# A change to a kernel

A Trainium2 kernel in raw Bass. Each change is traced through the code before it is run; then its result is given, and at the end why.

## The inputs

From the reference program:

~~~python
D_MODEL = 1024
BATCH = 1
SEQ = 256
DEPTH = 1
N_META = 16
DN_HEADS = 4
DN_HEAD_DIM = 128
DN_WIDTH = DN_HEADS * DN_HEAD_DIM
DN_CONV = 4
DN_CHUNK = 64
SB_HEADS = 8
SB_HEAD_DIM = 64
SB_WIDTH = SB_HEADS * SB_HEAD_DIM
SB_BLOCK = 128
N_BRANCH = 2
IN_COLS = 4 * DN_WIDTH + 2 * DN_HEADS + 3 * SB_WIDTH + N_BRANCH * D_MODEL
SPLIT_POINTS = [3 * DN_WIDTH, 4 * DN_WIDTH, 4 * DN_WIDTH + DN_HEADS, 4 * DN_WIDTH + 2 * DN_HEADS,
                4 * DN_WIDTH + 2 * DN_HEADS + 3 * SB_WIDTH]
COL_DN_V0 = 2 * DN_WIDTH
COL_SB_V0 = 4 * DN_WIDTH + 2 * DN_HEADS + 2 * SB_WIDTH
N_GROUPS = 4
EXPERTS_PER_GROUP = 8
TOP_K_IN_GROUP = 2
EXPERT_FF = 256
DEEPNORM_ALPHA = (2.0 * DEPTH) ** 0.25
DEEPNORM_BETA = (8.0 * DEPTH) ** -0.25
LN_EPS = 1e-5
RMS_EPS = 1e-6
DEPTH_2 = 2
N_MIXERS = 3
N_HEADS = 8
HEAD_DIM = D_MODEL // N_HEADS
ROT_DIM = HEAD_DIM // 4
ROPE_THETA = 500000.0
MOBA_BLOCK = 256
MOBA_TOPK = 3
Q_CHUNK = 16
POOL_WINDOWS = (2, 4, 8, 16)
CONV_WIDTH = 3
def setup_inputs(seed=0):
    out = dict(first_inputs(seed))
    for name, value in second_inputs(seed + 1).items():
        if name != "x":
            out[name + "_2"] = value
    return out
def setup_inputs(seed=0):
    import zlib
    import numpy as np
    out = dict(_drawn_inputs(seed))
    spreads = {}
    factors = {'b_gate': 8.0,
     'dn_norm_g': 7.009,
     'router_group_b': 8.0,
     'router_expert_b': 8.0,
     'norm_mix_2': 4.647,
     'norm_final_2': 22.976,
     'norm_mlp_2': 7.479,
     'pool_scale_2': 8.0}
    for name, (base, spread) in spreads.items():
        noise = np.random.default_rng([zlib.crc32(name.encode()), seed]).standard_normal(out[name].shape)
        drawn = base * np.exp(spread * noise) if base else spread * noise
        out[name] = __import__('jax').numpy.asarray(drawn.astype(out[name].dtype))
    for name, factor in factors.items():
        out[name] = (out[name] * factor).astype(out[name].dtype)
    return out
~~~

## The kernel

This version passes the check below. Parts that the changes do not touch are left out, as marked.

~~~python
import math
import numpy as np
import concourse.bass as bass
from concourse import mybir
F32 = mybir.dt.float32
F32R = mybir.dt.float32r
I32 = mybir.dt.int32
ALU = mybir.AluOpType
ACT = mybir.ActivationFunctionType
AX = mybir.AxisListType
P = 128
D = 1024
KD = D // P
SEQ = 256
NT = SEQ // P
META = 16
# ... lines 17 to 29 left out
CAP = 32
QUADS = NG * NE * CAP // P
PAIR = 2 * P
# ... lines 33 to 55 left out
def const_layout():
    at, out = 0, {}
# ... lines 58 to 61 left out
def shape_constants():
    lay, width = const_layout()
# ... lines 64 to 92 left out
def build(nc, t):
    lay, const_w = const_layout()
    mm, tr = nc.tensor.matmul, nc.tensor.transpose
    act = nc.scalar.activation
    tt, ts, stt = nc.vector.tensor_tensor, nc.vector.tensor_scalar, nc.vector.scalar_tensor_tensor
# ... lines 98 to 106 left out
    def S(name):
        if name not in named:
            named[name] = nc.alloc_semaphore(name)
        return named[name]
# ... lines 111 to 117 left out
    B = [nc.alloc_psum_tensor(f"bank{i}", [P, 512], F32)[:, :] for i in range(8)]
    ring = sb("ring", [P, SLOTS, UNIT])
    cst = sb("cst", [P, const_w])
    params = sb("params", [P, 4, D])
    X0 = sb("X0", [P, NT, D])
    X1 = sb("X1", [P, 2 * NT, D])
# ... lines 124 to 126 left out
    mv = sb("mv", [P, 3, 2])
# ... lines 128 to 135 left out
    def sm(cols):
        a = taken["small"]
        taken["small"] += cols
        assert taken["small"] <= 480
        return small[:, a:a + cols]
    def C(name, rows=P, cols=None):
        a, w = lay[name]
        return cst[0:rows, a:a + (cols or w)]
    def cube(ap, c):
        return ap.rearrange("p (c i) -> p c i", c=c)
# ... lines 146 to 193 left out
    sel = cube(reg(NT * PAIR), NT)
# ... lines 195 to 206 left out
    sl, sl2, oh1, oh2, e8, cmb, both = [cube(reg(2 * NE), 2) for _ in range(7)]
    picked, member, weight = [reg(2 * 32).rearrange("p (t g e) -> p t g e", t=2, g=NG) for _ in range(3)]
    outside, rank, tmp = [cube(reg(2 * 32), 2) for _ in range(3)]
    counts, over, pick = reg(32), reg(32), reg(32)
# ... lines 211 to 241 left out
    slot_g, slot_b = sm(KD), sm(KD)
    first_const = P + sum(SMALL.values())
    dng = sb("dng", [P, P])
    alog, dtb = sm(DN_H), sm(DN_H)
    ba = cube(sm(24), 3)
    be, ge, gt, gu = cube(sm(12), 3), cube(sm(12), 3), cube(sm(12), 3), cube(sm(12), 3)
    G, BE, DEC, ED, KF, CD, NBE, DL = [sm(NM) for _ in range(8)]
# ... lines 249 to 257 stand in the diff
        return w[k0 * P:(k0 + nk) * P, c0:c0 + nc_].rearrange("(k p) n -> p k n", p=P)
    def wide(w, c0, n=512, nk=KD, k0=0):
# ... lines 260 to 278 left out
    SPILLED = QUADS
# ... lines 280 to 314 left out
    def total(s_, main, per, c):
        return c if s_ is None else s_ * per + (main + c)
# ... lines 317 to 320 left out
    def up_count(s_, q):
        return total(s_, FIRST, MOE_UNITS, moe_unit(s_, q) + (4 if q < SPILLED else 1))
    def down_count(s_, q):
        return up_count(s_, q) + (2 if q < SPILLED else 1)
    def gather_index(s_, p, b):
        if s_ is not None:
            return 4 * p + b
        return b if p == 0 else 4 * p + 6 + b
# ... lines 329 to 334 stand in the diff
        unit(wide(t["attn_w_qkv_2"][0], 512 * i), "qkv", 2 * i + 2)
    for i in range(2):
# ... lines 337 to 375 left out
    def halves(name, n):
        return C(name).unsqueeze(1).broadcast_to([P, n, HW])
# ... lines 378 to 380 left out
        return PARTS if lv < META_LEVELS else PARTS[0:2]
    def inverse_count(lv, i=-1):
# ... lines 383 to 388 stand in the diff
    @block.sync
    def _(sp):
        def load(u, wait=True):
            if u >= SLOTS and wait:
                sp.wait_ge(S(freed[u - SLOTS][0]), freed[u - SLOTS][1])
            for a, k, src in units[u]:
                n = src.shape[2]
                sp.dma_start(slot(u)[:, a:a + k * n].rearrange("p (k n) -> p k n", k=k), src).then_inc(S(f"landed{u % SLOTS}"), 16)
        sp.dma_start(cst[:, 0:first_const], t["consts"][:, 0:first_const]).then_inc(S("cst_in"), 16)
        for i in range(NT):
            sp.dma_start(X0[:, i, :], t["x"][0, i * P:(i + 1) * P, :]).then_inc(S(f"x{i}_in"), 16)
        sp.dma_start(xmeta[:, :], t["meta_tokens"]).then_inc(S("meta_in"), 16)
        load(0)
        load(1)
        sp.dma_start(cst[:, first_const:], t["consts"][:, first_const:]).then_inc(S("squares_in"), 16)
        for u in range(2, U_TWO):
            load(u)
        def moe_load(s_, j, loads):
            if s_ is not None:
                sp.wait_ge(S("moe_unit"), total(s_, FIRST, MOE_UNITS, max(0, j - MOE_SLOTS + 1)))
            elif j >= MOE_SLOTS + 2:
                sp.wait_ge(S("moe_unit"), j - MOE_SLOTS + 1)
            elif j < 2:
                sp.wait_ge(S("mixed"), 4)
            elif j in (6, 7, 8):
                sp.wait_ge(S("mix_psum"), 4)
            elif j == 9:
                sp.wait_ge(S("permuted"), NT)
                sp.wait_ge(S("four_psum"), 8)
            else:
                of = U_TWO - 4 + (2, 3, 4, 5).index(j)
                sp.wait_ge(S(freed[of][0]), freed[of][1])
            for a, src in loads:
                sp.dma_start(moe_slot(s_, j)[:, a // HALF_U, a % HALF_U:a % HALF_U + src.shape[1]], src).then_inc(S(f"moe_in{moe_at(s_, j)}"), 16)
        for j in FIRST_USE:
            moe_load(None, j, moe_loads(j // 6, j % 6))
        for q in ORDER:
            if q == SPILLED:
                sp.wait_ge(S("over_made"), 1)
# ... lines 428 to 432 left out
        with sp.If(flag):
            with sp.Fori(0, PASSES - 1) as s_:
# ... lines 435 to 437 left out
            sp.wait_ge(S("moe_unit"), MOE_UNITS * PASSES + 2)
        for u in range(U_TWO, len(units)):
# ... lines 440 to 449 stand in the diff
            pool.dma_start(dst, src.partition_broadcast(P)).then_inc(S(name), 16)
# ... lines 451 to 467 left out
        line = Line(pool, "pool_line")
# ... lines 469 to 482 left out
        for what, name in ((SP, "sp_made"), (Z, "w_made")):
            pool.wait_ge(S(name), 1 if what is SP else 2)
# ... lines 485 to 498 left out
    def _(pe):
        def keep_going(n, bank=7):
# ... lines 501 to 510 left out
        def turned(b):
            pe.wait_ge(S("turned_act" if b % 2 == 0 else "turned_dve"), (13 if b % 2 == 0 else 9) + b // 2)
        pe.wait_ge(S("cst_in"), 16)
        for _ in range(14):
# ... lines 515 to 521 stand in the diff
            if k >= 4:
                pe.wait_ge(S("xT_act" if k % 2 == 0 else "xT_dve"), k // 2 - 1)
            for src, r, col in [(xmeta[:, :], META, 0), (X0[:, 0, :], P, META), (X0[:, 1, :], P, META + P)]:
# ... lines 525 to 531 left out
                pe.wait_ge(S("gate_out"), n - 3 - GATE0)
        def two_parts(u):
# ... lines 534 to 542 stand in the diff
                    if p_ == 2 and c == 0:
                        pe.wait_ge(S("split_lo"), 2 * u)
# ... lines 545 to 581 left out
        pe.wait_ge(S("wba_in"), 16)
        for i, (a, r) in enumerate([xblk(0), xblk(1), (0, META)]):
# ... lines 584 to 591 stand in the diff
        pe.wait_ge(S("proj_out"), N_FM)
        for c in range(8):
# ... lines 594 to 596 left out
            mm(SSQ_BANK[c % 4][:, 0:L], C("ones"), sq[:, c, :], start=True, stop=True).then_inc(S("ssq_psum"), 1)
# ... lines 598 to 608 left out
        mm(B[5][:, 32:104], C("ones"), row_sums, start=True, stop=True).then_inc(S("dec_psum"), 1)
        pe.wait_ge(S("g_made"), 2)
        pe.wait_ge(S("ba_out"), 3)
# ... lines 612 to 840 left out
        for u in (13, 14):
            for part in range(2):
                h = 2 * (u - 11) + part
                weights_split(h, "split_hi")
                for p_, i in [(p_, i) for p_ in range(3) for i in range(NT)] if part == 0 else [(p_, i) for i in range(NT) for p_ in range(3)]:
                    if p_ == 2 and i == 0:
                        weights_split(h, "split_lo")
                    for kk in range(4):
                        k = 4 * part + kk
                        if u == 13 and p_ < 2 and i == 0 and k % 2 == 0:
                            pe.wait_ge(S(("turned_act", "turned_dve")[p_]), k // 2 + 1)
# ... lines 852 to 858 left out
        for i in range(NT):
            pe.wait_ge(S("res"), i + 1)
# ... lines 861 to 864 left out
        for i in range(NT):
            for k in range(KD):
                if k % 4 == 0:
                    pe.wait_ge(S("xT_act"), 5 + 2 * i + k // 4 + 1)
# ... lines 869 to 882 stand in the diff
        mm(B[4][:, 32:64], C("strict"), of(1), start=True, stop=False)
# ... lines 884 to 896 stand in the diff
                for kk in range(2):
                    at = kk * PAIR + first
                    for i in range(NT):
# ... lines 900 to 906 stand in the diff
                    for i in range(NT):
                        last = mm(B[6 + n][:, c * P:(c + 1) * P], xhatP[:, i, 4 * n + c, :], sel_spill[:, i, :], start=(i == 0), stop=(i == NT - 1))
                last.then_inc(S("xs_psum"), 1)
        def moe_landed(s_, j):
            m = moe_at(s_, j)
            if m >= MOE_SLOTS:
                return pe.wait_ge(S(f"moe_in{m}"), 32)
# ... lines 914 to 919 stand in the diff
            w_ = [moe_slot(s_, j + e).rearrange("p b (k n) -> p b k n", k=KD) for e in range(4)]
            for k in range(KD):
                if q % 2 == 0 and k % 2 == 0:
                    gathered(s_, gather_index(s_, q // 2, k // 2))
                if q == 1 and s_ is None and k % 2 == 0:
                    gathered(None, SECOND + k // 2)
# ... lines 926 to 929 left out
        def up_spill():
# ... lines 931 to 933 left out
            gathered(None, SPILL_AT)
            gathered(None, SPILL_AT + 1)
# ... lines 936 to 938 left out
        def turn_hidden(s_, q):
# ... lines 940 to 946 stand in the diff
            last.then_inc(S("hT_psum"), 1)
        def down_quad(s_, q):
# ... lines 949 to 953 left out
            for half in range(2):
                for k in range(2):
                    for e in range(4):
                        at = slice(CAP * e, CAP * (e + 1))
                        last = mm(B[6 + half][at, :], hTs[:, k * P + CAP * e:k * P + CAP * (e + 1)], w_[e][:, k * D + half * 512:k * D + (half + 1) * 512], start=(k == 0), stop=(k == 1))
            last.then_inc(S("moe_unit"), 2)
        def down_spill():
            pe.wait_ge(S("hT_out"), nth(None, SPILLED))
# ... lines 962 to 977 left out
        def experts(s_, order):
# ... lines 979 to 983 left out
            for n, q in enumerate(order):
# ... lines 985 to 991 left out
                if q == SPILLED:
                    up_spill()
                else:
                    up_quad(s_, q)
# ... lines 996 to 1011 stand in the diff
                if q == SPILLED:
# ... lines 1013 to 1027 left out
        def attention():
# ... lines 1029 to 1118 left out
            for b in range(2):
                pe.wait_ge(S("turned_act"), 8 + b + 1)
# ... lines 1121 to 1125 left out
            for n in range(4):
                half = n % 2
                pe.wait_ge(S("split_hi"), SPLIT0 + 12 + 2 * half + 2)
                for b in (2, 3):
                    pe.wait_ge(S("turned_act"), 8 + b + 1)
# ... lines 1131 to 1181 left out
        def from_first(c):
            at, x_ = (c % 2) * SEQ, X1[:, 0, c * P:(c + 1) * P]
            mm(B[4 + c // 2][:, at:at + P], x_, bands[:, c // 2, 0, :], start=True, stop=True)
            mm(B[4 + c // 2][:, at + P:at + SEQ], x_, bands[:, c // 2, 2, :], start=True, stop=False)
        def from_second(c):
            at = (c % 2) * SEQ
# ... lines 1188 to 1205 left out
    def _(sc):
        line = Line(sc, "act_line")
        def four_copies(call):
            for b in (0, 2):
                sc.wait_ge(S("four_psum"), 4 * call + b + 1)
                act(xT[:, 2 * b:2 * b + 2, 0:SEQ], cube(B[4 + b], 2), ACT.Copy).then_inc(S("turned_act"), 1)
# ... lines 1212 to 1214 left out
        for at, n, src in ((12 * CONV, 1, t["ln_emb_g"]), (12 * CONV + KD, 1, t["ln_emb_b"]), (0, 0, t["dn_conv_w"][0]), (12 * CONV + 2 * KD, 2, t["norm_mix_2"]),
# ... lines 1216 to 1218 left out
            sc.dma_start(cwr[at:at + rows_.shape[0], :], rows_).then_inc(S("cw_in"), 16)
        sc.wait_ge(S("cst_in"), 16)
        def warm_sqrt():
            act(warm, C("one"), ACT.Sqrt)
        def deviation(n, cols, eps="eps5"):
            sc.wait_ge(S("var"), n)
# ... lines 1225 to 1230 stand in the diff
            act(xT[:, k, :], B[4 + k % 4][:, 0:L], ACT.Identity, scale=by_feature["emb_g"][:, k:k + 1], bias=by_feature["emb_b"][:, k:k + 1]).then_inc(S("xT_act"), 1)
        def first_split(u):
# ... lines 1233 to 1255 left out
        sc.wait_ge(S("ba_out"), 3)
        act(be, ba[:, :, 0:DN_H], ACT.Exp, scale=-1.0).then_inc(S("be_exp"), 1)
        sc.wait_ge(S("ga_abs"), 1)
        line(act(gt, gt, ACT.Exp, scale=-1.0))
        act(gt, gt, ACT.Ln, bias=C("one")).then_inc(S("ga_ln"), 1)
        sc.wait_ge(S("dn_small_in"), 48)
        act(alog, alog, ACT.Exp).then_inc(S("ga_ln"), 1)
        for c in range(8):
            sc.wait_ge(S("proj"), N_DN + c + 1)
            act(sbT[:, c, :], B[(N_DN + c) % 4][:, 0:L], ACT.Copy, scale=(SB_D ** -0.5 if c < 4 else 1.0)).then_inc(S("proj_out"), 1)
            if c in (3, 7):
                first_split(c // 4 + 5)
        for c in range(8):
            sc.wait_ge(S("ssq_psum"), c + 1)
            act(sq[:, c, :], SSQ_BANK[c % 4][:, 0:L], ACT.Ln, bias=C("eps6")).then_inc(S("ssq_ln"), 1)
        for c in range(8):
            sc.wait_ge(S("ssq_ln"), c + 1)
            act(sq[:, c, :], sq[:, c, :], ACT.Exp, scale=-0.5).then_inc(S("rnorm"), 1)
# ... lines 1274 to 1291 left out
        act(vb[:, 8, :], B[5][:, P:2 * P], ACT.Copy, scale=BE[:, 8:9]).then_inc(S("chunk_act"), 1)
# ... lines 1293 to 1312 left out
        for g in range(4):
            sc.wait_ge(S("z_psum"), g + 7)
            act(ZM[:, 2 * g:2 * g + 2, :], cube(B[(7, 0, 1, 2)[g]][0:META, :], 2), ACT.Copy).then_inc(S("zm_out"), 1)
        for i in range(NT):
# ... lines 1317 to 1319 left out
            root(4, ssq[:, 4 * i:4 * i + 4], rsd[:, 4 * i:4 * i + 4], 1.0 / 128, C("eps6")).then_inc(S("o_rstd"), 1)
# ... lines 1321 to 1324 left out
        for f, kw in ((ACT.Abs, {}), (ACT.Exp, {"scale": -1.0}), (ACT.Ln, {"bias": None})):
# ... lines 1326 to 1329 left out
            if f is ACT.Ln:
                act(SP[0:META, 3072:5120], srm, f, **km).then_inc(S("sp_ln"), 1)
# ... lines 1332 to 1360 left out
        act(Z[0:META, 3072:5120], Z[0:META, 3072:5120], ACT.Exp).then_inc(S("w_made"), 1)
# ... lines 1362 to 1369 left out
        for b in range(4):
            sc.wait_ge(S("four_psum"), b + 1)
            act(xTH[:, 2 * b:2 * b + 2, 0:SEQ], cube(B[4 + b], 2), ACT.Copy).then_inc(S("turned_act"), 1)
# ... lines 1373 to 1375 left out
        for i in range(NT):
            for b in range(2):
# ... lines 1378 to 1384 stand in the diff
        for b in range(4):
            sc.wait_ge(S("four_psum"), 4 + b + 1)
            for k in (2 * b, 2 * b + 1):
                last = act(xs[:, k, :], B[4 + b][:, (k % 2) * SEQ:(k % 2 + 1) * SEQ], ACT.Identity, scale=by_feature["ln1_g"][:, k:k + 1], bias=by_feature["ln1_b"][:, k:k + 1])
            last.then_inc(S("turned_act"), 1)
        sc.wait_ge(S("router_dve"), 2)
        act(gd, gd, ACT.Exp).then_inc(S("router_act"), 1)
        sc.wait_ge(S("router_dve"), 4)
        act(w2, w2, ACT.Exp).then_inc(S("router_act"), 1)
        def gathered(s_, n, dst, bk, k0, apart, first=0):
            sc.wait_ge(S("xs_psum"), total(s_, GATHERS, 4 * NG, n + 1))
            for j in range(dst.shape[1]):
                k, at, w = k0 + j, j * apart + first, dst.shape[2]
                last = act(dst[:, j, :], bk[:, at:at + w], ACT.Identity, scale=slot_g[:, k:k + 1], bias=slot_b[:, k:k + 1])
            last.then_inc(S("xs_act"), 1)
        def gather(s_, p, first=0, width=PAIR, shift=0):
            for b in (0, 2):
                gathered(s_, shift + gather_index(s_, p, b), xs[:, 2 * b:2 * b + 2, first:first + width], B[(5, 6, 7, 5)[b]], 2 * b, PAIR, first)
        def quad(s_, q):
            sc.wait_ge(S("moe_unit"), up_count(s_, q))
            act(sg, B[4][:, 0:FF], ACT.Silu).then_inc(S("sg_made"), 1)
            if q == QUADS - 1:
# ... lines 1407 to 1412 stand in the diff
            sc.wait_ge(S("hT_psum"), nth(s_, q))
# ... lines 1414 to 1416 left out
        def experts(s_, order):
            if s_ is None:
# ... lines 1419 to 1442 left out
        def turned_hi(call, scale, shift=None):
# ... lines 1444 to 1453 left out
        def mean_square(r, i, ready, count):
            sc.wait_ge(S(ready), count)
            return act(X1[:, i, :], X0[:, i, :], ACT.Square, accum_out=sq2[:, 2 * r + i:2 * r + i + 1])
        def deviation2(r, i, ready, count):
            line(mean_square(r, i, ready, count))
            act(std2[:, 2 * r + i:2 * r + i + 1], sq2[:, 2 * r + i:2 * r + i + 1], ACT.Sqrt, scale=1.0 / D, bias=C("eps6")).then_inc(S("std2"), 1)
        def att_o_hi(n):
            u, half = U_TWO + 6 + n // 2, slice((n % 2) * HALF_U, (n % 2 + 1) * HALF_U)
# ... lines 1462 to 1469 stand in the diff
        sc.wait_ge(S("affine2"), 1)
# ... lines 1471 to 1473 left out
        for i in range(NT):
            deviation2(0, i, "stream_made", 3 + i)
        sc.wait_ge(S("inv2"), 1)
        for n in range(12):
# ... lines 1478 to 1480 left out
            act(dst, B[n % 4], ACT.Copy, scale=inv2[:, i:i + 1]).then_inc(S("qkv_out"), 1)
# ... lines 1482 to 1488 left out
        for h in range(AT_H):
            sc.wait_ge(S("max_made"), h + 1)
            act(sc_[:, h, 0:P], B[h % 4][:, 0:P], ACT.Exp, scale=AT_D ** -0.5, bias=mxs[:, 0, h:h + 1], accum_out=sums[:, 0, h:h + 1])
            act(sc_[:, h, P:3 * P], B[h % 4][:, P:3 * P], ACT.Exp, scale=AT_D ** -0.5, bias=mxs[:, 1, h:h + 1], accum_out=sums[:, 1, h:h + 1]).then_inc(S("p_made"), 1)
        for b in range(4):
            sc.wait_ge(S("four_psum"), 8 + b + 1)
            act(xTH[:, 2 * b:2 * b + 2, 0:SEQ], cube(B[4 + b], 2), ACT.Copy).then_inc(S("turned_act"), 1)
# ... lines 1496 to 1498 left out
        def split_hi(m, q, jj=0, first=None):
# ... lines 1500 to 1504 left out
            else:
                sc.wait_ge(S(first[0]), first[1])
            hi_halves(u, q)
        def mlp(m):
            turned_hi(1 + m, by_feature[f"mlp{m}"])
            for i in range(NT):
                mean_square(1 + 2 * m, i, "res", NT + 4 * m + i + 1).then_inc(S("ms"), 1)
# ... lines 1512 to 1532 left out
        split_hi(1, 0, first=("mlp_down", 7))
        for i in range(NT):
            deviation2(2, i, "res", 5 + i)
        for g in (0, 2):
            sc.wait_ge(S("four_psum"), 12 + g + 1)
            for c in (2 * g, 2 * g + 1):
                last = act(xT[:, c, 0:SEQ], B[4 + g][:, (c % 2) * SEQ:(c % 2 + 1) * SEQ], ACT.Copy, scale=by_feature["mix1"][:, c:c + 1])
# ... lines 1540 to 1547 stand in the diff
        def four_copies(call):
            for b in (1, 3):
                dve.wait_ge(S("four_psum"), 4 * call + b + 1)
                nc.vector.tensor_copy(xT[:, 2 * b:2 * b + 2, 0:SEQ], cube(B[4 + b], 2)).then_inc(S("turned_dve"), 1)
        def moments(i, x, r):
            for j in range(2):
                line(nc.vector.bn_stats(stats[0:r, i, j, :], x[:, j * 512:(j + 1) * 512]))
            nc.vector.bn_aggr(mv[0:r, i, :], stats[0:r, i, :, :].rearrange("p a b -> p (a b)")).then_inc(S("var"), 1)
        def inverse_root(name, count, x, scale, eps, root, out, r=P, n=1):
            v, e = newton[0:r, 0:n], newton[0:r, 3:3 + n]
            line(ts(v, x, scale, eps, ALU.mult, ALU.add))
            dve.wait_ge(S(name), count)
            line(nc.vector.reciprocal(out, root))
            line(tt(e, out, out, ALU.mult))
            line(tt(e, e, v, ALU.mult))
            line(ts(e, e, -0.5, 1.5, ALU.mult, ALU.add))
            line(tt(out, out, e, ALU.mult))
        def inverse(n, cols, eps=LN_EPS):
            inverse_root("std", n, mv[:, cols, 1], 1.0, eps, lnv[:, cols], rst[:, cols], P, cols.stop - cols.start)
        def hat(out, x, i, r=P):
            return ts(out, x, mv[0:r, i, 0:1], rst[0:r, i:i + 1], ALU.subtract, ALU.mult)
        def inverse_rms(count, cols):
            inverse_root("std2", count, sq2[:, cols], 1.0 / D, RMS_EPS, std2[:, cols], inv2[:, cols], P, cols.stop - cols.start)
        def scaled(out, i, r, b):
            return stt(out, out, rst[0:r, i:i + 1], params[0:r, b, :], ALU.mult, ALU.add)
        line(nc.vector.memset(flat(mv), 0.0))
        tiles = [(X0[:, 0, :], P, "x0_in", 1), (X0[:, 1, :], P, "x1_in", 2), (xmeta[:, :], META, "meta_in", 0)]
        for x, r, sem, i in tiles:
            dve.wait_ge(S(sem), 16)
            moments(i, x, r)
# ... lines 1578 to 1585 stand in the diff
        for k in range(1, KD, 2):
            dve.wait_ge(S("xT_psum"), k + 1)
            ts(xT[:, k, :], B[4 + k % 4][:, 0:L], by_feature["emb_g"][:, k:k + 1], by_feature["emb_b"][:, k:k + 1], ALU.mult, ALU.add).then_inc(S("xT_dve"), 1)
        def first_low(u):
            for i in range(2):
                half = slice(i * HALF_U, (i + 1) * HALF_U)
# ... lines 1592 to 1608 left out
        dve.wait_ge(S("ba_psum"), 2)
        nc.vector.tensor_copy(ba[:, 0:2, :], cube(B[4][:, 0:16], 2)).then_inc(S("ba_out"), 1)
        nc.vector.tensor_copy(ba[0:META, 2, :], B[4][0:META, 16:24]).then_inc(S("ba_out"), 1)
        dve.wait_ge(S("ba_psum"), 3)
        nc.vector.tensor_copy(ba[:, 2, :], B[4][:, 32:40]).then_inc(S("ba_out"), 1)
        dve.wait_ge(S("ba_out"), 3)
        dve.wait_ge(S("dn_small_in"), 48)
        line(tt(gu, ba[:, :, DN_H:2 * DN_H], dtb.unsqueeze(1).broadcast_to([P, 3, DN_H]), ALU.add))
        stt(gt, gu, -1.0, gu, ALU.mult, ALU.max).then_inc(S("ga_abs"), 1)
# ... lines 1618 to 1628 left out
        dve.nop().then_inc(S("g_made"), 1)
# ... lines 1630 to 1641 left out
        for c in range(8):
            dve.wait_ge(S("rnorm"), c + 1)
            stt(conv_out[:, c, :], conv_out[:, c, :], (128 ** -0.5 if c < 4 else 1.0), sq[:, c, :], ALU.mult, ALU.mult).then_inc(S("normed"), 1)
# ... lines 1645 to 1671 left out
        ts(kdec[:, 8, :], B[5][:, 0:P], KF[:, 8:9], None, ALU.mult).then_inc(S("chunk_dve"), 1)
# ... lines 1673 to 1704 left out
        for i in range(NT):
            dve.wait_ge(S("inv_xax"), inverse_count(INNER, i))
            ts(XIT[upper_, PARTS[i], lower_], cube(XAX_BANK[i][upper_, 0:4 * HW], 4), -1.0, None, ALU.mult).then_inc(S("inv_step"), 1)
# ... lines 1708 to 1738 left out
        def gate(n):
            u, i = n // 2, n % 2
            cols = slice((u % 2) * 512, (u % 2 + 1) * 512)
            dve.wait_ge(S("proj"), GATE0 + n + 1)
            tt(gates[:, i, u // 2, cols], B[(GATE0 + n) % 4 if n else 6], params[:, 2 + u // 2, cols], ALU.add).then_inc(S("gate_out"), 1)
# ... lines 1744 to 1751 left out
        stt(SP[:, 0:3072], Z[:, 0:3072], 0.0, SP[:, 0:3072], ALU.max, ALU.add).then_inc(S("sp_made"), 1)
        for n in range(2, 8):
            gate(n)
            if n in (4, 6):
                half = n // 2 - 2
                at = slice(2048 * half, 2048 + 1024 * half)
                dve.wait_ge(S("masked"), 2)
                dve.wait_ge(S("sp_ln"), half + 2)
                tt(SPL[:, at], SP[:, at], f32(SPH[half]), ALU.subtract).then_inc(S("sp_made"), 1)
            if n in (3, 5):
# ... lines 1762 to 1764 left out
                tt(X0[:, i, :], X0[:, i, :], params[:, 1, :], ALU.add).then_inc(S("stream_made"), 1)
# ... lines 1766 to 1781 left out
        for g in range(4):
            hs = slice(2 * g, 2 * g + 2)
            dve.wait_ge(S("later_psum"), g + 7)
            tt(ZM[:, hs, :], ZM[:, hs, :], cube(B[(6, 7, 4, 5)[g]][0:META, :], 2), ALU.subtract).then_inc(S("later_out"), 1)
# ... lines 1786 to 1806 left out
        for b in range(4):
            dve.wait_ge(S("turned_act"), b + 1)
# ... lines 1809 to 1812 left out
        for n in range(4):
# ... lines 1814 to 1816 left out
            if half:
                stt(x, x, ALPHA, B[n], ALU.mult, ALU.add).then_inc(S("res"), 1)
                dve.wait_ge(S("res"), i + 1)
            else:
                line(stt(x, x, ALPHA, B[n], ALU.mult, ALU.add))
            line(nc.vector.bn_stats(stats[:, 1 + i, half, :], x))
            if half:
                nc.vector.bn_aggr(mv[:, 1 + i, :], stats[:, 1 + i, :, :].rearrange("p a b -> p (a b)")).then_inc(S("var"), 1)
# ... lines 1825 to 1831 stand in the diff
            hat(X0[:, i, :], X0[:, i, :], 1 + i).then_inc(S("xhat"), 1)
        line(stt(mean_rst, mv[:, 1:1 + NT, 0], -1.0, rst[:, 1:1 + NT], ALU.mult, ALU.mult))
        for i in range(NT):
            last = stt(logit_0[:, i, :], row_1, mean_rst[:, i:i + 1], row_0, ALU.mult, ALU.add)
# ... lines 1836 to 1839 left out
        last.then_inc(S("router_dve"), 1)
        dve.wait_ge(S("router_dve"), 1)
# ... lines 1842 to 1844 left out
        dve.nop().then_inc(S("router_dve"), 1)
# ... lines 1846 to 1861 left out
        spread = lambda out, vals: [tt(out[:, i], oh[:, i, :].unsqueeze(2).broadcast_to([P, NG, NE]), vals[:, i, :].unsqueeze(1).broadcast_to([P, NG, NE]), ALU.mult) for i in range(NT)][-1]
        spread(member, both).then_inc(S("router_dve"), 1)
        line(tt(w2, top2, top1, ALU.subtract))
        dve.nop().then_inc(S("router_dve"), 1)
        dve.wait_ge(S("router_dve"), 3)
# ... lines 1867 to 1877 stand in the diff
            for i in range(NT):
# ... lines 1879 to 1885 stand in the diff
                k, at, w = k0 + j, j * apart + first, dst.shape[2]
                last = ts(dst[:, j, :], bk[:, at:at + w], slot_g[:, k:k + 1], slot_b[:, k:k + 1], ALU.mult, ALU.add)
            last.then_inc(S("xs_dve"), 1)
        def gather(s_, p, first=0, width=PAIR, shift=0):
            for b in (1, 3):
                gathered(s_, shift + gather_index(s_, p, b), xs[:, 2 * b:2 * b + 2, first:first + width], B[(5, 6, 7, 5)[b]], 2 * b, PAIR, first)
# ... lines 1892 to 1907 left out
        last.then_inc(S("sel_made"), 1)
# ... lines 1909 to 1925 left out
        for i in range(NT):
            last = ts(selw_spill[:, i, :], sel_spill[:, i, :], spill_w[:, i:i + 1], None, ALU.mult)
        last.then_inc(S("sel_weighed"), 1)
        def quad(s_, q):
            dve.wait_ge(S("sg_made"), nth(s_, q))
            by_k = lambda a: a.rearrange("s (p k) -> s k p", k=2)
# ... lines 1932 to 1937 stand in the diff
            dve.wait_ge(S("moe_unit"), down_count(s_, q))
            nc.vector.tensor_copy(ysb[:, 512:1024], B[7]).then_inc(S("y_dve"), 1)
            if q < QUADS - 2 and q % 2 == 0:
                select(q // 2 + 1)
# ... lines 1942 to 1949 left out
        def collect(s_):
            for n in range(4):
                dve.wait_ge(S("scat"), total(s_, 4, 4, n + 1))
                tt(part_of(spare_sum, n), part_of(spare_sum, n), B[n], ALU.add).then_inc(S("moe_out"), 1)
        def angles():
# ... lines 1955 to 1968 left out
            dve.nop().then_inc(S("turned"), 1)
# ... lines 1970 to 1979 left out
        with dve.If(flag):
# ... lines 1981 to 1984 left out
            with dve.Fori(0, PASSES - 1) as s_:
                ts(rank, rank, -float(CAP), None, ALU.add).then_inc(S("next_ranks"), 1)
# ... lines 1987 to 1994 left out
            dve.wait_ge(S("moe_out"), 4 * PASSES + 8)
# ... lines 1996 to 2002 stand in the diff
            ins = hat(part_of(X1, n), B[n], 1)
        ins.then_inc(S("xhat"), 1)
        def turned_lo(call, scale, shift=None):
# ... lines 2006 to 2026 left out
        for i in range(NT):
            line(tt(X0[:, i, :], X1[:, i, :], params[:, 2, :], ALU.mult))
            tt(X0[:, i, :], X0[:, i, :], params[:, 3, :], ALU.add).then_inc(S("stream_made"), 1)
        line(nc.vector.tensor_copy(ident_r, ident))
        line(nc.vector.tensor_copy(neg_r, C("neg")))
        dve.wait_ge(S("std2"), 2)
        inverse_rms(2, slice(0, 2))
        dve.nop().then_inc(S("inv2"), 1)
# ... lines 2035 to 2053 left out
        def row_maxima(h):
# ... lines 2055 to 2057 left out
            ts(mxs[:, :, h], mxs[:, :, h], -AT_D ** -0.5, None, ALU.mult).then_inc(S("max_made"), 1)
# ... lines 2059 to 2080 left out
        for b in range(4):
            dve.wait_ge(S("turned_act"), 8 + b + 1)
# ... lines 2083 to 2089 left out
        for n in range(4):
            i, half = n // 2, n % 2
            x = X0[:, i, half * 512:(half + 1) * 512]
            dve.wait_ge(S("att_o"), n + 1)
# ... lines 2094 to 2099 stand in the diff
                for pr in range(2):
                    hs = slice(2 * pr, 2 * pr + 2)
# ... lines 2102 to 2135 left out
            for n in range(4):
                dve.wait_ge(S("mlp_down"), 11 * m + 8 + n)
# ... lines 2138 to 2145 stand in the diff
            inverse_rms(3 + i, slice(4 + i, 5 + i))
            ts(X1[:, i, :], X0[:, i, :], inv2[:, 4 + i:5 + i], None, ALU.mult).then_inc(S("pool_in"), 1)
        for g in (1, 3):
            dve.wait_ge(S("four_psum"), 12 + g + 1)
            for c in (2 * g, 2 * g + 1):
                last = ts(xT[:, c, 0:SEQ], B[4 + g][:, (c % 2) * SEQ:(c % 2 + 1) * SEQ], by_feature["mix1"][:, c:c + 1], None, ALU.mult)
            last.then_inc(S("turned_dve"), 1)
        split_lo(1, 1)
        for n in range(4):
            i, cols = n // 2, slice((n % 2) * 512, (n % 2 + 1) * 512)
            dve.wait_ge(S("pooled"), n + 1)
            ins = tt(X0[:, i, cols], X0[:, i, cols], B[n], ALU.add)
# ... lines 2158 to 2167 stand in the diff
        'router_expert_b', 'expert_w_gate', 'expert_w_up', 'expert_w_down', 'ln2_g', 'ln2_b', 'positions_2', 'norm_mix_2',
        'norm_mlp_2', 'attn_w_qkv_2', 'attn_w_o_2', 'pool_w_2', 'pool_scale_2', 'mlp_w_up_2', 'mlp_w_down_2', 'norm_final_2']
# ... lines 2170 to 2183 left out
~~~

## The check

Each version is built for the chip and then run in the instruction-level simulator with its race detector on. The run must end, and the outputs must be finite and agree with the reference within bounds. A version can fail by a data race, a semaphore race, a deadlock, NaN or inf, wrong values, a read of memory that it has not written, or a refusal by the build. The simulator fills memory that was never written with NaN and refuses most reads of bytes that still belong to an earlier tile.

## Change 1, to the kernel above

~~~diff
--- before.py
+++ after.py
@@ -249,9 +249,10 @@
     lnv, rst = sm(4), sm(4)
     warm = sm(1)
     newton = sm(6)
-    hat_shift = sm(1)
+    hat_shift, first_shift = sm(1), sm(1)
+    half_sq, half_mean = sm(2), sm(1)
+    ssq, rsd = sm(8), sm(8)
     mean_rst = sm(NT)
-    ssq, rsd = sm(8), sm(8)
     sq2, std2, inv2 = sm(10), sm(10), sm(10)
     ident = C("ident")
     def rows(w, k0, nk, c0, nc_):
@@ -329,6 +330,8 @@
     SECOND, SPILL_AT = 4, 8
     GATHERS = 4 * NG + 6
     def pair_made(s_, p):
+        return total(s_, 6, 4, p + 1 if s_ is not None else p + 3 if p else 2)
+    def pair_weighed(s_, p):
         return total(s_, 5, 4, p + 1 if s_ is not None or p == 0 else p + 2)
     U_TWO = len(units)
     for i in range(6):
@@ -383,6 +386,8 @@
         return 3 * min(lv, META_LEVELS) + 2 * max(0, lv - META_LEVELS) + i + 1
     def with_rows(lv, i):
         return lv < INNER if i < 2 else lv < META_LEVELS - 1
+    FIRST_HALF, SECOND_HALF = slice(0, D // 2), slice(D // 2, D)
+    OUT_PARTS = [(0, slice(0, D)), (1, FIRST_HALF), (1, SECOND_HALF)]
     AX_BANK = B[0], B[1], B[6][:, 0:HW]
     ROW_BANK = B[2], B[3], B[6][:, HW:2 * HW]
     XAX_BANK = B[4], B[5], B[6][:, 2 * HW:3 * HW]
@@ -440,10 +445,10 @@
             if u < U_TWO + SLOTS:
                 sp.wait_ge(S("moe_unit"), FIRST - 7 + (u - U_TWO))
             load(u, u >= U_TWO + SLOTS)
-        for i in range(NT):
-            sp.wait_ge(S("out_made"), 1 + i)
-            sp.dma_start(t["out"][0, i * P:(i + 1) * P, :], X1[:, i, :]).then_inc(S("stored"), 16)
-        sp.wait_ge(S("stored"), 16 * NT)
+        for n, (i, cols) in enumerate(OUT_PARTS):
+            sp.wait_ge(S("out_made"), 1 + n)
+            sp.dma_start(t["out"][0, i * P:(i + 1) * P, cols], X1[:, i, cols]).then_inc(S("stored"), 16)
+        sp.wait_ge(S("stored"), 16 * len(OUT_PARTS))
     @block.gpsimd
     def _(pool):
         def bcast(dst, src, name):
@@ -515,7 +520,7 @@
             mm(B[3][:, 0:first_const], ident, cst[:, 0:first_const], start=True, stop=True)
         pe.wait_ge(S("cw_in"), 16 * 9)
         tr(B[2][:, 0:P], cwr[:, :], ident).then_inc(S("ba_psum"), 1)
-        for _ in range(19):
+        for _ in range(12):
             mm(B[3][:, 0:first_const], ident, cst[:, 0:first_const], start=True, stop=True)
         pe.wait_ge(S("embedded"), 3)
         for k in range(KD):
@@ -534,9 +539,14 @@
             w_hi, w_lo = first_hi[u % 2], wlo[:, u % SLOTS, :]
             pe.wait_ge(S("split_hi"), 2 * u)
             return [(w_hi, inTH), (w_hi, inTL), (w_lo, inTH)]
+        def beta_rows():
+            pe.wait_ge(S("ba_out"), 2)
+            mm(B[4][:, 32:40], C("rep", META), ba[0:META, 2, :], start=True, stop=True).then_inc(S("ba_psum"), 1)
         def split_features(u):
             passes = two_parts(u)
             for c in range(4):
+                if (u, c) == (3, 1):
+                    beta_rows()
                 n = group[0]
                 bank_free(n)
                 for p_, (w_, x_) in enumerate(passes):
@@ -584,8 +594,6 @@
             for k in range(KD):
                 last = mm(B[4][0:r, 8 * i:8 * i + 8], xT[:, k, a:a + r], wba[:, k, :], start=(k == 0), stop=(k == KD - 1))
         last.then_inc(S("ba_psum"), 1)
-        pe.wait_ge(S("ba_out"), 2)
-        mm(B[4][:, 32:40], C("rep", META), ba[0:META, 2, :], start=True, stop=True).then_inc(S("ba_psum"), 1)
         for u in (3, 4):
             split_features(u)
         split_tokens(5, [xblk(0), xblk(1)])
@@ -869,14 +877,13 @@
                 last = mm(B[i][:, 0:36], xs[:, k, i * P:(i + 1) * P], wr[:, k, :], start=(k == 0), stop=(k == KD - 1))
         last.then_inc(S("router_psum"), 1)
         turn(X0, "xhat", 0, "four_psum")
-        def carry(b):
-            pe.wait_ge(S("turned_act"), 4 + b + 1)
-            for i in range(NT):
+        def carry(i, blocks):
+            for b in blocks:
+                pe.wait_ge(S("turned_act"), 4 + b + 1)
                 for k in (2 * b, 2 * b + 1):
                     mm(B[2 * i + k // 4][:, (k % 4) * P:(k % 4 + 1) * P], xs[:, k, i * P:(i + 1) * P], ident, start=(k % 4 == 0), stop=False)
         pe.wait_ge(S("router_dve"), 1)
-        carry(0)
-        carry(1)
+        carry(0, (0, 1))
         pe.wait_ge(S("router_dve"), 3)
         of = lambda i: member[:, i].rearrange("p g e -> p (g e)")
         mm(B[4][:, 0:32], C("strict"), of(0), start=True, stop=True)
@@ -884,13 +891,12 @@
         mm(B[4][:, 32:64], C("ones"), of(0), start=False, stop=True)
         mm(B[4][:, 64:96], C("ones"), of(0), start=True, stop=False)
         mm(B[4][:, 64:96], C("ones"), of(1), start=False, stop=True).then_inc(S("router_psum"), 1)
-        carry(2)
-        carry(3)
+        carry(0, (2, 3))
         def gathered(s_, n):
             name = "xs_act" if n % 2 == 0 else "xs_dve"
             pe.wait_ge(S(name), total(s_, GATHERS // 2, 2 * NG, n // 2 + 1))
         def gather(s_, p, first=0, width=PAIR, shift=0):
-            pe.wait_ge(S("sel_made"), pair_made(s_, p))
+            pe.wait_ge(S("sel_made"), pair_made(s_, p) - (1 if width < PAIR and first == 0 else 0))
             for b in range(4):
                 if b == 3:
                     gathered(s_, shift + gather_index(s_, p, 0))
@@ -900,7 +906,7 @@
                         last = mm(B[(5, 6, 7, 5)[b]][:, at:at + width], xhatP[:, i, 2 * b + kk, :], sel[:, i, first:first + width], start=(i == 0), stop=(i == NT - 1))
                 last.then_inc(S("xs_psum"), 1)
         def gather_spill():
-            pe.wait_ge(S("sel_made"), 2)
+            pe.wait_ge(S("sel_made"), 3)
             for n in range(2):
                 gathered(None, SECOND + 1 + n)
                 for c in range(4):
@@ -914,6 +920,8 @@
             main, per = 32 * len(range(m + 2, FIRST, MOE_SLOTS)), 32 * len(range(m, MOE_UNITS, MOE_SLOTS))
             pe.wait_ge(S(f"moe_in{m}"), total(s_, main, per, 32 * ((j - (2 if s_ is None else 0)) // MOE_SLOTS + 1)))
         def up_quad(s_, q):
+            if q == 0 and s_ is None:
+                pe.wait_ge(S("router_dve"), 5)
             j = moe_unit(s_, q)
             for e in range(4):
                 moe_landed(s_, j + e)
@@ -940,7 +948,7 @@
             pe.wait_ge(S("hid"), nth(s_, q))
             for k in range(2):
                 tr(B[4][:, k * P:(k + 1) * P], hid[:, k * P:(k + 1) * P], ident)
-            pe.wait_ge(S("sel_weighed"), 2 if q == SPILLED else pair_made(s_, q // 2))
+            pe.wait_ge(S("sel_weighed"), 2 if q == SPILLED else pair_weighed(s_, q // 2))
             for i in range(NT):
                 picks = selw_spill[:, i, :] if q == SPILLED else selw[:, i, (q % 2) * P:(q % 2 + 1) * P]
                 last = tr(B[4][:, (2 + i) * P:(3 + i) * P], picks, ident)
@@ -996,16 +1004,20 @@
                 if n and not last_one:
                     y_copied(s_, order[n - 1])
                 if q == 0 and s_ is None:
+                    carry(1, range(4))
                     gather(None, 0, P, P, SECOND)
+                if q == 1 and s_ is None:
                     gather_spill()
+                    gathered(None, SPILL_AT)
+                    gathered(None, SPILL_AT + 1)
                 if q % 2 and q < QUADS - 1:
                     gather(s_, q // 2 + 1)
                 if n and not last_one:
                     scatter(s_, order[n - 1], n == 1 and s_ is not None, False)
                 turn_hidden(s_, q)
                 if q == 0 and s_ is None:
-                    gathered(None, SPILL_AT)
-                    gathered(None, SPILL_AT + 1)
+                    gathered(None, SECOND + 1)
+                    gathered(None, SECOND + 2)
                 if q % 2 and q < QUADS - 1:
                     gathered(s_, gather_index(s_, q // 2 + 1, 1))
                     gathered(s_, gather_index(s_, q // 2 + 1, 2))
@@ -1225,6 +1237,8 @@
             act(lnv[:, cols], mv[:, cols, 1], ACT.Sqrt, bias=C(eps)).then_inc(S("std"), 1)
         warm_sqrt()
         deviation(3, slice(0, 3))
+        sc.wait_ge(S("var"), 4)
+        act(X0[:, 1, :], X0[:, 1, :], ACT.Identity, scale=rst[:, 2:3], bias=first_shift).then_inc(S("embedded"), 1)
         sc.wait_ge(S("cw_out"), 1)
         for k in range(0, KD, 2):
             sc.wait_ge(S("xT_psum"), k + 1)
@@ -1378,7 +1392,7 @@
                 sc.wait_ge(S("xT_psum"), KD + 2 * i + b + 1)
                 act(xs[:, 4 * b:4 * b + 4, i * P:(i + 1) * P], cube(B[4 + 2 * i + b], 4), ACT.Copy).then_inc(S("xT_act"), 1)
             if i == 0:
-                deviation(5, slice(1, 3))
+                deviation(6, slice(1, 3))
         for i in range(NT):
             sc.wait_ge(S("xhat"), i + 1)
             act(xhatP[:, i], X0[:, i, :].rearrange("q (p k) -> q k p", k=KD), ACT.Copy).then_inc(S("permuted"), 1)
@@ -1407,6 +1421,7 @@
                 warm_sqrt()
             if q == 0 and s_ is None:
                 gather(None, 0, P, P, SECOND)
+            if q == 1 and s_ is None:
                 gathered(None, SPILL_AT, xs_spill[:, 0:4, :], B[6], 0, P)
             if q % 2 and q < QUADS - 1:
                 gather(s_, q // 2 + 1)
@@ -1462,8 +1477,8 @@
             landed(sc, u)
             act(o_hi[n], slot(u)[:, half], ACT.Copy).then_inc(S("split_hi"), 1)
         qkv_hi(0)
-        deviation(7, slice(1, 3), "eps5a")
-        sc.wait_ge(S("var"), 8)
+        deviation(8, slice(1, 3), "eps5a")
+        sc.wait_ge(S("var"), 9)
         for half in range(2):
             ins = act(X1[:, 1, half * 512:(half + 1) * 512], B[2 + half], ACT.Identity, scale=rst[:, 2:3], bias=hat_shift)
         ins.then_inc(S("hat_act"), 1)
@@ -1540,8 +1555,13 @@
             last.then_inc(S("turned_act"), 1)
         split_hi(1, 1, first=("mlp_down", 11))
         mlp(1)
-        for i in range(NT):
-            deviation2(4, i, "res", 9 + i)
+        deviation2(4, 0, "res", 9)
+        for n, cols in enumerate((FIRST_HALF, SECOND_HALF)):
+            sc.wait_ge(S("res"), 10 + n)
+            line(act(X1[:, 1, cols], X0[:, 1, cols], ACT.Square, accum_out=half_sq[:, n:n + 1]))
+            if n == 0:
+                line(act(half_mean, half_sq[:, 0:1], ACT.Identity, scale=1.0 / D, bias=C("eps6")))
+        act(std2[:, 9:10], half_sq[:, 1:2], ACT.Sqrt, scale=1.0 / D, bias=half_mean).then_inc(S("std2"), 1)
     @block.vector
     def _(dve):
         line = Line(dve, "dve_line")
@@ -1578,8 +1598,10 @@
         dve.wait_ge(S("var"), 3)
         dve.wait_ge(S("cst_in"), 16)
         inverse(1, slice(0, 3))
+        ts(first_shift, mv[:, 2, 0:1], rst[:, 2:3], -1.0, ALU.mult, ALU.mult).then_inc(S("var"), 1)
         for x, r, sem, i in tiles:
-            hat(x, x, i, r).then_inc(S("embedded"), 1)
+            if i != 2:
+                hat(x, x, i, r).then_inc(S("embedded"), 1)
         dve.wait_ge(S("ba_psum"), 1)
         nc.vector.tensor_copy(vecs, B[2][:, 0:P]).then_inc(S("cw_out"), 1)
         dve.wait_ge(S("cw_out"), 1)
@@ -1825,7 +1847,7 @@
         b3 = lambda a, n: a.unsqueeze(2).broadcast_to([P, 2, n])
         b2 = lambda name, n: C(name).unsqueeze(1).broadcast_to([P, 2, n])
         red = nc.vector.tensor_reduce
-        dve.wait_ge(S("var"), 5)
+        dve.wait_ge(S("var"), 6)
         inverse(2, slice(1, 3))
         for i in range(NT):
             dve.wait_ge(S("xT_psum"), KD + 2 * i + 2)
@@ -1867,11 +1889,11 @@
         line(ts(outside, member.rearrange("p t g e -> p t (g e)"), -1024.0, 1024.0, ALU.mult, ALU.add))
         dve.wait_ge(S("router_psum"), 2)
         line(tt(rank, cube(B[4][:, 0:64], 2), outside, ALU.add))
-        line(nc.vector.tensor_copy(counts, B[4][:, 64:96]))
-        def select(p):
+        def select(p, first=0, n=8):
             for i in range(NT):
-                slots = C("iota")[:, 0:CAP].unsqueeze(1).broadcast_to([P, 8, CAP])
-                last = tt(cube(sel[:, i, :], 8), slots, rank[:, i, 8 * p:8 * p + 8].unsqueeze(2).broadcast_to([P, 8, CAP]), ALU.is_equal)
+                slots = C("iota")[:, 0:CAP].unsqueeze(1).broadcast_to([P, n, CAP])
+                at = slice(8 * p + first, 8 * p + first + n)
+                last = tt(cube(sel[:, i, CAP * first:CAP * (first + n)], n), slots, rank[:, i, at].unsqueeze(2).broadcast_to([P, n, CAP]), ALU.is_equal)
             last.then_inc(S("sel_made"), 1)
         def weigh(s_, p):
             dve.wait_ge(S("sel_made"), pair_made(s_, p))
@@ -1879,7 +1901,10 @@
                 w_ = weight[:, i].rearrange("p g e -> p (g e)")[:, 8 * p:8 * p + 8].unsqueeze(2).broadcast_to([P, 8, CAP])
                 last = tt(cube(selw[:, i, :], 8), cube(sel[:, i, :], 8), w_, ALU.mult)
             last.then_inc(S("sel_weighed"), 1)
-        select(0)
+        select(0, 0, 4)
+        select(0, 4, 4)
+        nc.vector.tensor_copy(counts, B[4][:, 64:96]).then_inc(S("router_dve"), 1)
+        dve.wait_ge(S("router_dve"), 5)
         def gathered(s_, n, dst, bk, k0, apart, first=0):
             dve.wait_ge(S("xs_psum"), total(s_, GATHERS, 4 * NG, n + 1))
             for j in range(dst.shape[1]):
@@ -1932,6 +1957,7 @@
             tt(cube(hid, 2), by_k(sg), by_k(B[4][:, FF:2 * FF]), ALU.mult).then_inc(S("hid"), 1)
             if q == 0 and s_ is None:
                 gather(None, 0, P, P, SECOND)
+            if q == 1 and s_ is None:
                 gathered(None, SPILL_AT + 1, xs_spill[:, 4:8, :], B[7], 4, P)
             if q % 2 and q < QUADS - 1:
                 gather(s_, q // 2 + 1)
@@ -1996,7 +2022,7 @@
         dve.wait_ge(S("moe_out"), 4)
         for i in range(NT):
             nc.vector.bn_aggr(mv[:, 1 + i, :], stats[:, 1 + i, :, :].rearrange("p a b -> p (a b)")).then_inc(S("var"), 1)
-        dve.wait_ge(S("var"), 7)
+        dve.wait_ge(S("var"), 8)
         inverse(3, slice(1, 3), LN_EPS / ALPHA ** 2)
         ts(hat_shift, mv[:, 2, 0:1], rst[:, 2:3], -1.0, ALU.mult, ALU.mult).then_inc(S("var"), 1)
         for n in range(2):
@@ -2094,6 +2120,8 @@
             ins = tt(x, x, B[n], ALU.add)
             if half:
                 ins.then_inc(S("res"), 1)
+        def output(i, cols):
+            stt(X1[:, i, cols], X0[:, i, cols], inv2[:, 8 + i:9 + i], params[:, 1, cols], ALU.mult, ALU.mult).then_inc(S("out_made"), 1)
         def mlp(m):
             turned_lo(1 + m, by_feature[f"mlp{m}"])
             def square(j, jj=0, wait=True):
@@ -2138,8 +2166,12 @@
                 i = n // 2
                 x = X0[:, i, (n % 2) * 512:(n % 2 + 1) * 512]
                 ins = stt(x, B[n], inv2[:, 2 + 4 * m + i:3 + 4 * m + i], x, ALU.mult, ALU.add)
-                if n % 2:
+                if n % 2 or (m, n) == (1, 2):
                     ins.then_inc(S("res"), 1)
+                if (m, n) == (1, 2):
+                    dve.wait_ge(S("std2"), 5)
+                    inverse_rms(5, slice(8, 9))
+                    output(0, slice(0, D))
         mlp(0)
         for i in range(NT):
             dve.wait_ge(S("std2"), 3 + i)
@@ -2158,10 +2190,10 @@
             if n % 2:
                 ins.then_inc(S("res"), 1)
         mlp(1)
-        for i in range(NT):
-            dve.wait_ge(S("std2"), 5 + i)
-            inverse_rms(5 + i, slice(8 + i, 9 + i))
-            stt(X1[:, i, :], X0[:, i, :], inv2[:, 8 + i:9 + i], params[:, 1, :], ALU.mult, ALU.mult).then_inc(S("out_made"), 1)
+        dve.wait_ge(S("std2"), 6)
+        inverse_root("std2", 6, half_sq[:, 1:2], 1.0 / D, half_mean, std2[:, 9:10], inv2[:, 9:10])
+        output(1, FIRST_HALF)
+        output(1, SECOND_HALF)
     block_cm.__exit__(None, None, None)
 _INS = ['x', 'meta_tokens', 'ln_emb_g', 'ln_emb_b', 'w_in', 'b_gate', 'dn_conv_w', 'dn_a_log', 'dn_dt_bias', 'dn_norm_g',
         'w_branch_dn', 'w_branch_sb', 'w_out', 'ln1_g', 'ln1_b', 'router_group_w', 'router_group_b', 'router_expert_w',
~~~

### Trace

1. The diff, in order.
   - Allocation: `sm` grows by first_shift 1, half_sq 2 and half_mean 1, four columns in all; `ssq, rsd` only moves.
   - `pair_made` is renumbered and `pair_weighed` keeps the old count. OUT_PARTS has three stores on `out_made` and `stored`.
   - PE: warm-up 19 to 12; `beta_rows` (B[4][:,32:40]) moves inside unit 3; `carry` is split by token tile (B[0..1], B[2..3]); `gather` and `gather_spill` waits change; `up_quad` gains `router_dve` 5; the spill gather moves from q=0 to q=1.
   - ScalarE: normalises X0[:,1]; `var` counts are 6, 8, 9; the spill evacuation moves to q=1; the last row's squares are taken in halves.
   - VectorE: first_shift, a half-width `select`, `counts` moved later, the spill evacuation at q=1, early `output(0)`, halves for row 1.

2. Does `var` stay consistent? Three `moments` give 3, and first_shift gives 4. The two `bn_aggr` after the mixer give 5 and 6, matching `deviation(6, ...)` and the VectorE wait for 6. The MoE pair gives 7 and 8, and hat_shift gives 9. ScalarE waits for 8 and 9. All increments come from VectorE in order. `std` still runs 1, 2, 3.

3. Who orders X0[:,1]? `inverse(1, ...)` ends in `line`, so rst is complete before first_shift reads it, and first_shift's completion makes `var` 4. ScalarE then computes x*rst - mean*rst, which is the hat. VectorE skips only i=2, so `embedded` reaches 2+1=3, PE's wait. Later VectorE work on X0[:,1] follows its `xT_psum` waits, which follow PE's `embedded` wait. The path is closed.

4. Can `beta_rows` hang? It runs at (3,1), after unit 3's first group. That group is number 12, if `N_DN` is 12, in bank 0, and needs group 8 evacuated; ScalarE's wait for `ba_out` 3 precedes only the evacuation of group 12. Group 13 asks for bank 1 after the small matmul is issued. The remaining need is `split_lo` 6 for unit 3, at p_=2, c=0. VectorE blocks on `ba_psum` 3, so `first_low(3)` must be issued before that; its call is in a left-out part, and nothing printed places it later. B[4] itself is safe, as `ba_out` 2 means both reads of it have finished.

5. `sel_made`: select(0,0,4) gives 1 and select(0,4,4) gives 2, spill gives 3, and pairs 1, 2, 3 give 4, 5, 6. `pair_made(None,0)`=2, p=1 gives 4, p=3 gives 6. For a loop pass, s_*4+6+p+1 starts at 7. The first narrow gather waits 2-1=1 and reads columns 0:128, exactly what 4 experts times 32 fill. The second, first=P, waits 2. `gather_spill` waits 3. `sel_weighed` is still one per pair, so the old formula is right there: p=1 gives 3 after pair 0 and spill.

6. Could `counts` be overwritten in B[4]? The copy is now after two selects. `router_dve` reaches 1, 2, 3, 4 as before and 5 with the copy. PE's gathers go to B[5..7]. `up_quad` waits for 5 at q=0 before its B[4] work. `dve.wait_ge(S("router_dve"), 5)` orders later VectorE reads of counts, and `line` on rank covers the selects.

7. Does delaying `carry(1, ...)` let xs be overwritten? The first gather's evacuation writes xs[:,:,0:128]. `carry(0, ...)` read that half earlier on PE; the Trainium skill's tensor engine page says matmuls complete in program order, so `xs_psum` implies those reads ended. `carry(1, range(4))` reads 128:256 and precedes the gather whose evacuation writes 128:256. Banks: i=0, k=0..3 in B[0], k=4..7 in B[1]; i=1 in B[2], B[3]. Starts fall on k=0 and k=4 only, so each bank's written bits are cleared once. The first scatter is at n=1, after the carry at q=0. The seeds therefore all stand before accumulation. Closed.

8. Spill move, run by hand. q=0: indices 4..7 use B[5], B[6], B[7], B[5]. `down_quad(0)` writes B[6] and B[7]; PE first waits for SECOND+1=5 and SECOND+2=6, precisely the evacuations of those banks. q=1: `up_quad` waits 4, 5, 6, 7, which also frees B[5]. `y_copied` comes before the spill writes to B[6], B[7]. Gathers 8 and 9 go there; PE waits for both, then gather(1) uses indices 10..13.
   ScalarE evacuates 8 then 10, 12; VectorE 9 then 11, 13, the numbering `gather_index(None,1,b)`=10+b expects. Both reach the spill after silu or hid of q=1, which need only `up_quad(1)`, already issued. No cycle forms. `select(1)` follows down_count(0), after both pair-0 gathers have read sel.
   The order must not put SPILLED before q=1; ORDER is left out. The passing numbering puts spill gathers at 8, 9 before pair 1, which does not conflict.

9. Final stage counts. `res` is 8 before mlp(1): n=1 gives 9, n=2 gives 10, n=3 gives 11. ScalarE waits 9, 10, 11. At 10, X0[:,1,0:512] is final; at 11 the other half is. `std2` is 4 before this; deviation2(4,0) gives 5 and the half path gives 6. VectorE stops after n=2 for 5, which depends only on `res` 9 and ScalarE finishing its mlp work, whose input side precedes these down products. No wait cycle is seen.

10. Arithmetic and scratch. half_mean = s0/D + eps, std = sqrt(s1/D + half_mean): the full mean plus eps. `line` closes both accumulator outputs before use. VectorE's `ts(v, x, 1/D, half_mean, mult, add)` has an immediate and a [P,1] fp32 pointer, which the skill's vector page allows. The square scratch X1[:,0,:] is finished before `std2` 5 and overwritten by output(0) after it; X1[:,1] likewise at 6. inv2[:,9:10] is written through `line` before its two reads.

11. Stores: `out_made` 1 is row 0, 2 and 3 are row 1 halves, matching OUT_PARTS; `stored` waits for 48. The ScalarE scratch writes while row 0 is stored touch X1[:,1] only. The norm_final row in params[:,1] is read a little earlier; its load wait is in a left-out line.

12. Space: four more fp32 columns must keep `taken["small"]` within 480; the total cannot be formed.

13. Weighing: every renumbered count agrees. The riskiest access is the spill gather into B[6], B[7] around `down_quad(0)`, closed by the waits on SECOND+1 and SECOND+2, then `y_copied`, and then SPILL_AT and SPILL_AT+1. The residual doubt is where `first_low(3)` stands against `ba_psum` 3. The forecast is a pass.

Verdict before the run: it passes the check (chance of passing: 80 in 100).

### Result

The version passed the check.

## Why change 1 passed

A near version failed with a data race:

~~~text
PsumBankConflict: PSUM bank conflict (core 0): PE WRITE(bank4) and the earlier DVE READ(bank4) both use PSUM bank 4, partitions 0-31, and nothing orders them: the earlier instruction is DVE instruction #357 and engine PE is only synchronized with DVE instructions through #354.
Prior Instruction I-7526 : DVE TensorCopy out=[dt.float32@arena_set+5218:[[19456, 128], [1, 32]]] in=[dt.float32@bank4_set+64:[[512, 128], [1, 32]]]  update:S[dve_line]++1
[cut]
~~~

From that version to this one:

~~~diff
--- before.py
+++ after.py
@@ -922,5 +922,5 @@
         def up_quad(s_, q):
             if q == 0 and s_ is None:
-                pe.wait_ge(S("router_dve"), 4)
+                pe.wait_ge(S("router_dve"), 5)
             j = moe_unit(s_, q)
             for e in range(4):
@@ -1904,6 +1904,6 @@
         select(0, 0, 4)
         select(0, 4, 4)
-        line(nc.vector.tensor_copy(counts, B[4][:, 64:96]))
-        dve.nop().then_inc(S("router_dve"), 1)
+        nc.vector.tensor_copy(counts, B[4][:, 64:96]).then_inc(S("router_dve"), 1)
+        dve.wait_ge(S("router_dve"), 5)
         def gathered(s_, n, dst, bk, k0, apart, first=0):
             dve.wait_ge(S("xs_psum"), total(s_, GATHERS, 4 * NG, n + 1))
~~~

The place most easily broken is PSUM bank 4. This change moves the copy of `B[4][:, 64:96]` into `counts` from before the selection to after both half-width selects. PE's narrow gather waits only for `sel_made` 1, given by `select(0, 0, 4)`, so it no longer covers the copy. `up_quad` at q=0 then writes bank 4.

The printed increments of `router_dve` before the copy are four: the logits, a `nop`, `spread(member, both)` and another `nop`. The copy gives the fifth, and `up_quad` waits with `pe.wait_ge(S("router_dve"), 5)`.

The near version gave the fifth increment too, by a `nop` after the copy, but PE waited for 4, which is reached before the copy. Its message names the copy (DVE #357, input `bank4_set+64`) against a PE write to bank 4, with PE synchronised only through #354. That is likely the last instruction of `select(0, 0, 4)`, since two more select instructions and then the copy follow it.

The code decides the count. The PSUM skill page gives the bank rule, and says that an increment attached to the engine instruction fires on completion. Whether a wait for 5 with the old `nop` would pass was not run.

On a chip. No chip run of this version is shown, and a pass in the simulator leaves that open.

The trace in hindsight. The forecast was right, and step 6 decided it: `router_dve` "reaches 1, 2, 3, 4 as before and 5 with the copy", with `up_quad` waiting for 5. Step 5 gives the other half, a first gather that waits only for `sel_made` 1. Step 13 called the spill gather the riskiest access; the near run shows a failure at the bank 4 copy instead. Step 4 rested on left-out lines for `first_low(3)` and `bank_free`, step 8 on ORDER, step 11 on the `params` load and step 12 on the column total. The pass settles these in the simulator: no deadlock, no race, and the build accepted the space.

To carry over. When a PSUM read is moved behind the increments that used to cover it, count the semaphore's increments up to the read's own and check that the next writer of that bank waits for that number, not the one before, or that something else still orders it behind the read.
